# A change to a kernel

A Trainium2 kernel in raw Bass. Each change is traced through the code before it is run; then its result is given, and at the end why.

## The inputs

From the reference program:

~~~python
D_MODEL = 1024
BATCH = 1
SEQ = 512
DEPTH = 1
DEC_BATCH = 8
DEC_SEQ = 16
PAST_LEN = 512
CHUNK = 64
Q_BLOCK = 128
MIX_WIDTH = D_MODEL
SB_HEADS = 8
SB_HEAD_DIM = MIX_WIDTH // 2 // SB_HEADS
SB_WIDTH = SB_HEADS * SB_HEAD_DIM
MLA_HEADS = 8
MLA_NOPE_DIM = 64
MLA_ROPE_DIM = 32
MLA_V_DIM = (MIX_WIDTH - SB_WIDTH) // MLA_HEADS
MLA_WIDTH = MLA_HEADS * MLA_V_DIM
MLA_Q_RANK = 384
MLA_KV_RANK = 256
MLA_QK_DIM = MLA_NOPE_DIM + MLA_ROPE_DIM
MLA_SCALE = MLA_QK_DIM ** -0.5
ROPE_BASE = 10000.0
IN_SPLITS = (SB_WIDTH, 2 * SB_WIDTH, 3 * SB_WIDTH,
             3 * SB_WIDTH + MLA_Q_RANK, 3 * SB_WIDTH + MLA_Q_RANK + MLA_KV_RANK)
IN_WIDTH = 3 * SB_WIDTH + MLA_Q_RANK + MLA_KV_RANK + MLA_ROPE_DIM
PEER_HEADS = 8
PEER_N_KEYS = 128
PEER_N_EXPERTS = PEER_N_KEYS * PEER_N_KEYS
PEER_KEY_DIM = 256
PEER_HALF = PEER_KEY_DIM // 2
PEER_TOPK = 16
PEER_TOKEN_BLOCK = 256
ADA_SCALE = 0.5
NORM_EPS = 1e-6
kernel_name = 'sb_mla_peer_streaming_encoder_step'
def setup_inputs(seed: int = 0) -> dict:
    key = jax.random.key(seed)
    ks = iter(jax.random.split(key, 40))
    f32 = jnp.float32
    def nrm(shape, scale):
        return jax.random.normal(next(ks), shape, f32) * scale
    def gain(shape):
        return 1.0 + 0.02 * jax.random.normal(next(ks), shape, f32)
    L, D = DEPTH, D_MODEL
    return {
        'x_prompt': nrm((BATCH, SEQ, D), 1.0),
        'x_sample': nrm((DEC_BATCH, DEC_SEQ, D), 1.0),
        'c_prompt': nrm((BATCH, D), 1.0),
        'c_sample': nrm((DEC_BATCH, D), 1.0),
        'cache_sb_k': nrm((L, DEC_BATCH, PAST_LEN, SB_HEADS, SB_HEAD_DIM), 1.0),
        'cache_sb_v': nrm((L, DEC_BATCH, PAST_LEN, SB_HEADS, SB_HEAD_DIM), 1.0),
        'cache_mla_ckv': nrm((L, DEC_BATCH, PAST_LEN, MLA_KV_RANK), 1.0),
        'cache_mla_krope': nrm((L, DEC_BATCH, PAST_LEN, MLA_ROPE_DIM), 1.0),
        'w_ada': nrm((L, D, 6 * D), ADA_SCALE * D ** -0.5),
        'b_ada': nrm((L, 6 * D), 0.01),
        'g_mix_pre': gain((L, D)),
        'g_mix_post': gain((L, D)),
        'g_ffn_pre': gain((L, D)),
        'g_ffn_post': gain((L, D)),
        'w_in': nrm((L, D, IN_WIDTH), D ** -0.5),
        'g_q_lat': gain((L, MLA_Q_RANK)),
        'g_kv_lat': gain((L, MLA_KV_RANK)),
        'w_uq': nrm((L, MLA_Q_RANK, MLA_HEADS * MLA_QK_DIM), MLA_Q_RANK ** -0.5),
        'w_uk': nrm((L, MLA_KV_RANK, MLA_HEADS, MLA_NOPE_DIM), MLA_KV_RANK ** -0.5),
        'w_uv': nrm((L, MLA_KV_RANK, MLA_HEADS, MLA_V_DIM), MLA_KV_RANK ** -0.5),
        'g_sb_out': gain((L, SB_WIDTH)),
        'g_mla_out': gain((L, MLA_WIDTH)),
        'w_out': nrm((L, MIX_WIDTH, D), MIX_WIDTH ** -0.5),
        'w_peer_q': nrm((L, D, PEER_HEADS * PEER_KEY_DIM), D ** -0.5),
        'sub_keys_1': nrm((L, PEER_N_KEYS, PEER_HALF), PEER_HALF ** -0.5),
        'sub_keys_2': nrm((L, PEER_N_KEYS, PEER_HALF), PEER_HALF ** -0.5),
        'u_experts': nrm((L, PEER_N_EXPERTS, D), D ** -0.5),
        'v_experts': nrm((L, PEER_N_EXPERTS, D), 1.0),
    }
def setup_inputs(seed=0):
    import zlib
    import numpy as np
    out = dict(_drawn_inputs(seed))
    spreads = {}
    factors = {'g_ffn_post': 8.0, 'g_q_lat': 2.751}
    for name, (base, spread) in spreads.items():
        noise = np.random.default_rng([zlib.crc32(name.encode()), seed]).standard_normal(out[name].shape)
        drawn = base * np.exp(spread * noise) if base else spread * noise
        out[name] = jnp.asarray(drawn.astype(out[name].dtype))
    for name, factor in factors.items():
        out[name] = (out[name] * factor).astype(out[name].dtype)
    return out
~~~

## The kernel

This version passes the check below. Parts that the changes do not touch are left out, as marked.

~~~python
import math
from contextlib import ExitStack
import numpy as np
import concourse.bass as bass
from concourse import mybir
F32 = mybir.dt.float32
U32 = mybir.dt.uint32
BF16 = mybir.dt.bfloat16
F32R = mybir.dt.float32r
ALU = mybir.AluOpType
ACT = mybir.ActivationFunctionType
AX_X = mybir.AxisListType.X
P = 128
D = 1024
KD = D // P
# ... lines 16 to 20 left out
N = SEQ + NSEQ * STEP
# ... lines 22 to 24 left out
GT = 2
DT = NT - GT
DN = DT * P
CHUNK = 64
H = 8
HD = 64
# ... lines 31 to 35 left out
QK = HD + ROPE
LAT = QR + KVR + ROPE
INW = 3 * SBW + LAT
NKEYS = 128
TOPK = 16
# ... lines 41 to 49 left out
HI, LO = 0, 1
PASSES = ((HI, HI), (HI, LO), (LO, HI))
# ... lines 52 to 67 left out
def constant_table():
    t = np.zeros((P, NCONST), np.float32)
    def put(name, a):
        at, n = CCOL[name]
# ... lines 72 to 90 left out
class Step:
    def __init__(self, eng, sem, at=0):
        self.eng, self.sem, self.n = eng, sem, at
# ... lines 94 to 97 left out
    def wait(self, n=None):
        self.eng.wait_ge(self.sem, self.n if n is None else n)
def build(nc, A):
# ... lines 101 to 103 left out
    def sb(name, kb, shape, dt=F32):
        return nc.alloc_sbuf_tensor_at(name, shape, dt, offset=BASE + int(kb * KB))
    def run(phase):
        mine = {}
        def sem(name):
            if name not in mine:
                mine[name] = nc.alloc_semaphore(name)
            return mine[name]
        phase(nc, A, env | {"sem": sem, "env": env})
        nc.clear_and_free_semaphores(list(mine.values()))
        nc.all_engine_barrier()
    with ctx:
        PS = ctx.enter_context(nc.psum_tensor("PS", [P, 8, 512], F32))
        const = sb("const", 0, [P, NCONST])
        C = {k: const[:, a:a + n] for k, (a, n) in CCOL.items()}
        ident = C["ident"]
# ... lines 120 to 128 left out
        env = dict(locals())
# ... lines 130 to 133 left out
def phase_condition_and_project(nc, A, env):
    sb, sem, PS, ident = (env[k] for k in ("sb", "sem", "PS", "ident"))
# ... lines 136 to 140 left out
    win = [[sb(f"win_{'hl'[s]}{i}", 102 + 32 * i + 16 * s, [P, KD * SBW], F32R) for s in (HI, LO)] for i in range(2)]
# ... lines 142 to 180 left out
    with nc.Block() as block:
# ... lines 182 to 218 left out
        def _(act):
# ... lines 220 to 232 left out
            def normed(t):
                if t >= 2:
                    act.wait_ge(xT_psum, 2 * (t - 1))
                act.activation(xn[t % 2][:], x[:, t, :], ACT.Copy, scale=stat[:, 2, t:t + 1]).then_inc(xn_ready, 1)
            def upper(t):
                cols = slice(t * P, (t + 1) * P)
                act.wait_ge(hT_ready, 2 * (t + 1))
                act.activation(hin[HI][:, :, cols], hT[:, :, cols], ACT.Copy).then_inc(h_hi, 1)
            def keys(t):
# ... lines 242 to 245 left out
                act.activation(ktok[t % 2][:], PS[:, t % 2, :], ACT.Copy).then_inc(tok_ready[0], 1)
# ... lines 247 to 252 left out
            def upper_columns(g, i=0):
# ... lines 254 to 258 left out
                act.activation(win[g % 2][HI][:, half(g, i)], raw[:, half(g, i)], ACT.Copy).then_inc(w_hi, 1)
# ... lines 260 to 284 left out
            for t in range(NT):
                act.wait_ge(tok_psum[2], t + 1)
                act.activation(lat[:, t, 0:LAT // 2], PS[:, t % 2, 0:LAT // 2], ACT.Copy).then_inc(tok_ready[2], 1)
            upper_columns(4)
        @block.tensor
        def _(pe):
            pe.wait_ge(const_in, 16)
            pe.wait_ge(vec_in, 16 * len(VECTORS))
            pe.transpose(PS[:, 1, 0:NV], vrow[:], ident[0:NV, 0:NV]).then_inc(small_T, 1)
            pe.wait_ge(c_in, 32)
            pe.transpose(PS[:, 0, 0:NC_ * KD], crow[:], ident[0:NC_ * KD, 0:NC_ * KD]).then_inc(small_T, 1)
# ... lines 296 to 304 left out
            def turn(t):
                pe.wait_ge(xn_ready, t + 1)
                for b in range(2):
                    if t >= 2:
                        pe.wait_ge(hT_ready, 2 * (t - 2) + b + 1)
                    for j in range(4):
                        k = 4 * b + j
                        mm = pe.transpose(PS[:, 4 + 2 * (t % 2) + b, j * P:(j + 1) * P], xn[t % 2][:, k * P:(k + 1) * P], ident)
                    mm.then_inc(xT_psum, 1)
# ... lines 314 to 365 left out
        def _(dve):
# ... lines 367 to 377 left out
            dve.tensor_scalar(stat[:, 1, 0:NT], stat[:, 0, 0:NT], 1.0 / D, EPS, ALU.mult, ALU.add).then_inc(x_rstd, 1)
# ... lines 379 to 395 left out
            def lower(t):
                cols = slice(t * P, (t + 1) * P)
                dve.wait_ge(h_hi, t + 1)
                dve.tensor_tensor(hin[LO][:, :, cols], hT[:, :, cols], hin[HI][:, :, cols], ALU.subtract).then_inc(h_lo, 1)
# ... lines 400 to 439 left out
def phase_latents(nc, A, env):
    sb, sem, PS, C, ident = (env[k] for k in ("sb", "sem", "PS", "C", "ident"))
    vecT, stat, lat, junk, qT = (env[k] for k in ("vecT", "stat", "lat", "junk", "qT"))
    CQ, CK = QR // P, KVR // P
# ... lines 444 to 486 left out
    with nc.Block() as block:
# ... lines 488 to 512 left out
        def _(act):
# ... lines 514 to 521 left out
            for t in range(NT):
                act.activation(lat[:, t, nq:nkv], lat[:, t, nq:nkv], ACT.Copy, scale=stat[:, 5, t:t + 1]).then_inc(qn_ready, 1)
            def latent_columns(t):
# ... lines 525 to 528 left out
                if t < PT:
                    act.activation(kmT[HD:QK, :, t * P:(t + 1) * P], src.unsqueeze(1).broadcast_to((ROPE, H, P)), ACT.Copy).then_inc(kr_evac, 1)
                else:
                    act.activation(krT[:], PS[0:QK, 1, KVR:KVR + P], ACT.Copy).then_inc(kr_evac, 1)
            latent_columns(0)
            for t in range(NT):
# ... lines 535 to 537 left out
                act.activation(qtok[t % 2][:].rearrange("p (a b) -> p a b", a=2), PS[:, 2:4, 0:H * QK // 2], ACT.Copy).then_inc(up_ready, 1)
# ... lines 539 to 541 left out
                act.activation(qmT[:, 0:4, t * P:(t + 1) * P], PS[0:QK, 4, :].rearrange("p (h n) -> p h n", h=4), ACT.Copy).then_inc(qm_ready[0], 1)
            for i in range(0, NITEM, 2):
                act.wait_ge(item_psum[0], i // 2 + 1)
                act.activation(*item_target(i), ACT.Copy).then_inc(item_ready[0], 1)
        @block.tensor
        def _(pe):
            def latents(t):
# ... lines 549 to 561 left out
                pe.transpose(PS[0:QK, 1, KVR:KVR + P], krpad[:, t, :], ident).then_inc(cl_psum, 1)
# ... lines 563 to 615 left out
        def _(dve):
# ... lines 617 to 632 left out
            dve.sem_inc(kr_ready, 1)
# ... lines 634 to 643 left out
            for t in range(NT):
# ... lines 645 to 662 left out
                dve.sem_inc(rot_ready, 1)
# ... lines 664 to 668 left out
def phase_prompt_attention(nc, A, env):
    sb, sem, PS, C, ident = (env[k] for k in ("sb", "sem", "PS", "C", "ident"))
# ... lines 671 to 687 left out
    S = {n: sem("pa_" + n) for n in names}
# ... lines 689 to 693 left out
    with nc.Block() as block:
# ... lines 695 to 705 left out
        def _(act):
# ... lines 707 to 724 left out
            def transposed(r, dst, psum, done, used):
# ... lines 726 to 729 left out
                act.activation(dst[:, 0, 0:i + 1, :], PS[:, 4, 0:W(r)].rearrange("p (k n) -> p k n", n=P), ACT.Copy).then_inc(S[done], 1)
# ... lines 731 to 734 left out
            for r, (i, hp) in enumerate(ROUNDS):
# ... lines 736 to 741 left out
                act.activation(omT[:, hp, i * P:(i + 1) * P], PS[:, 7, 0:P], ACT.Copy).then_inc(S["om_out"], 1)
# ... lines 743 to 746 left out
        def _(pe):
# ... lines 748 to 755 left out
            def mla_scores(r):
# ... lines 757 to 763 left out
                mm.then_inc(S["s_psum"], 1)
# ... lines 765 to 808 left out
        def _(dve):
            def start(r):
                w = W(r)
                dve.wait_ge(S["s_psum"], r + 1)
# ... lines 813 to 839 left out
            for r, (i, hp) in enumerate(ROUNDS):
# ... lines 841 to 849 left out
                dve.tensor_tensor(t2[:, :, 0:w], PS[:, 0:2, 0:w], t2[:, :, 0:w], ALU.subtract).then_inc(S["logit"], 1)
# ... lines 851 to 866 left out
def phase_sample_attention(nc, A, env):
    sb, sem, PS, C, ident = (env[k] for k in ("sb", "sem", "PS", "C", "ident"))
    stat, qT, kT, qmT, ckvT, krT, qabsT, osT, omT = (env[k] for k in ("stat", "qT", "kT", "qmT", "ckvT", "krT", "qabsT", "osT", "omT"))
    KBLK, CQ, CK = PAST // P, SBW // P, KVR // P
# ... lines 871 to 892 left out
    S = {n: sem("sa_" + n) for n in names}
    IN = {n: [sem(f"sa_{n}{i}") for i in range(2)] for n in ("kc_in", "vc_in", "cc_in", "kr_in", "new_in")}
    turn = [S["turn0"], S["turn1"]]
# ... lines 896 to 901 left out
    def loop(eng, body):
        with eng.Fori(0, NSEQ // 2 - 1) as pair:
            body(pair, 0, True, True)
            body(pair, 1, True, True)
        body(NSEQ // 2 - 1, 0, True, False)
        body(NSEQ // 2 - 1, 1, False, False)
# ... lines 908 to 927 left out
    def evacuate_first(eng, copy, mine, i):
        for n in range(KV):
            if (i * KV + n) % 2 == mine:
                eng.wait_ge(S["turned"], i * KV + n + 1)
                copy(*cache_target(n, mine)).then_inc(turn[mine], 1)
    def evacuate(eng, copy, mine, pair, e, ns, caches):
        for n in ns:
            if parity(e, n, caches) == mine:
                eng.wait_ge(S["turned"], piece(pair, e, n, caches) + 1)
                copy(*(weight_target(n, mine) if n < OWN else cache_target(n - OWN, mine))).then_inc(turn[mine], 1)
    with nc.Block() as block:
        @block.sync
        def _(sp):
# ... lines 941 to 955 left out
            with sp.Fori(1, NSEQ // 2) as it:
                for e in range(2):
                    sp.wait_ge(S["turned"], it * (2 * PER) + ((e - 2) * PER + KV))
# ... lines 959 to 973 left out
        def _(act):
# ... lines 975 to 977 left out
            act.sem_inc(turn[0], 1)
            act.sem_inc(S["ol_out"], 1)
# ... lines 980 to 994 left out
            def body(pair, e, more, caches):
# ... lines 996 to 998 left out
                act.activation(olatT[:, :, :, bass.ds(b * STEP, STEP)],
                               PS[:, 7, 0:CK * P].rearrange("p (c h q) -> p c h q", c=CK, h=H), ACT.Copy).then_inc(S["ol_out"], 1)
# ... lines 1001 to 1017 left out
        def _(pe):
            def turn_piece(out, ins, bank, before):
                pe.wait_ge(turn[bank], before)
                for k, (o, i, idn) in enumerate(zip(out, ins, [ident] * len(ins))):
                    mm = pe.transpose(o, i, idn)
                mm.then_inc(S["turned"], 1)
            def cache_pieces(e, count, ns, bank_of, before):
                for n in ns:
                    bank = bank_of(n)
                    if n < CQ:
                        src, arrived, rows, width = kc[e], "kc_in", P, slice(n * P, (n + 1) * P)
                    elif n < CQ + CK:
                        src, arrived, rows, width = cc[e], "cc_in", P, slice((n - CQ) * P, (n - CQ + 1) * P)
                    else:
                        src, arrived, rows, width = kr[e], "kr_in", QK, slice(0, QK)
# ... lines 1033 to 1036 left out
            pe.wait_ge(turn[0], (KV + 1) // 2 + 1)
            pe.wait_ge(turn[1], KV // 2 + 1)
            def scores(b):
# ... lines 1040 to 1052 left out
                pe.matmul(s_new, qrot[:], wide(krT[:, bass.ds(b * STEP, STEP)]), start=False, stop=True).then_inc(S["s_psum"], 1)
            scores(0)
            cache_pieces(1, 16, range(KV), lambda n: (KV + n) % 2, lambda n: (KV + n) // 2 + 1)
            def body(pair, e, more, caches):
                b = pair * 2 + e
                for w, (src, need) in enumerate(((pr, "p_ready"), (t2, "a_ready"))):
# ... lines 1059 to 1067 left out
                    pe.wait_ge(turn[bank], before(pair, e, n, caches) + 1)
                    pe.wait_ge(turn[1 - bank], before(pair, e, n + 1, caches) + 1)
                    if w == 0:
                        pe.wait_ge(IN["new_in"][e], pair * 32 + 32)
# ... lines 1072 to 1077 left out
                    else:
                        pe.wait_ge(IN["vc_in"][e], pair * 16 + 16)
# ... lines 1080 to 1092 left out
            for h in range(H):
                rows = slice((h % 2) * HD, (h % 2 + 1) * HD)
# ... lines 1095 to 1099 left out
        def _(dve):
            def copy(dst, src):
                return dve.tensor_copy(dst, src)
            def queries(b):
                for j in range(2):
                    rows = slice(j * HD, (j + 1) * HD)
# ... lines 1106 to 1109 left out
                dve.tensor_copy(qabs[:].rearrange("p c (h q) -> p c h q", q=STEP), qabsT[:, :, :, bass.ds(b * STEP, STEP)]).then_inc(S["q_ready"], 1)
                dve.tensor_copy(qrot[:].rearrange("p (h q) -> p h q", q=STEP), qmT[:, :, new_cols(b)]).then_inc(S["q_ready"], 1)
            dve.sem_inc(turn[1], 1)
            dve.sem_inc(S["os_out"], 1)
# ... lines 1114 to 1116 left out
            def weights(b, weights_turned):
                dve.wait_ge(S["s_psum"], b + 1)
# ... lines 1119 to 1128 left out
                if weights_turned is not None:
                    dve.wait_ge(S["turned"], weights_turned)
                dve.tensor_tensor_scan(t2[:, ::-1], C["ones"][:, 0:1].broadcast_to((P, KEYS)), t1[:, ::-1], 0.0, ALU.mult, ALU.add).then_inc(S["tail"], 1)
                dve.wait_ge(S["tail"], b + 1)
                dve.tensor_tensor(t2[:], z, t2[:], ALU.subtract).then_inc(S["logit"], 1)
# ... lines 1134 to 1136 left out
            def body(pair, e, more, caches):
# ... lines 1138 to 1145 left out
                for j in range(2):
                    rows = slice(j * HD, (j + 1) * HD)
# ... lines 1148 to 1153 left out
def phase_merge(nc, A, env):
    sb, sem, PS, C, ident = (env[k] for k in ("sb", "sem", "PS", "C", "ident"))
# ... lines 1156 to 1170 left out
    S = {n: sem("mg_" + n) for n in names}
# ... lines 1172 to 1178 left out
    with nc.Block() as block:
# ... lines 1180 to 1194 left out
        def _(act):
            for g, (o, _) in enumerate(groups):
                act.activation(sq[:, g * CW:(g + 1) * CW, :], o[:], ACT.Square).then_inc(S["squared"], 1)
            for i in range(4):
                act.wait_ge(S["row_psum"], i + 1)
                act.activation((gmix, gffn)[i // 2][:, i % 2, :].rearrange("p (b n) -> p b n", b=2),
                               PS[:, 4:6, :] if i % 2 else PS[:, 6:8, :], ACT.Copy).then_inc(S["row_ready"], 1)
# ... lines 1202 to 1216 left out
            for t in range(NT):
# ... lines 1218 to 1222 left out
                act.activation(xn[t % 2][:], x[:, t, :], ACT.Copy, scale=stat[:, 5, t:t + 1]).then_inc(S["xn_ready"], 1)
# ... lines 1224 to 1226 left out
        def _(pe):
# ... lines 1228 to 1258 left out
            def turn(t):
                pe.wait_ge(S["xn_ready"], t + 1)
                if t == 0:
                    pe.wait_ge(S["row_ready"], 4)
                for b in range(2):
                    if t >= 2:
                        pe.wait_ge(S["h_ready"], 2 * (t - 2) + b + 1)
                    for j in range(4):
                        k = 4 * b + j
                        mm = pe.transpose(PS[:, 4 + 2 * (t % 2) + b, j * P:(j + 1) * P], xn[t % 2][:, k * P:(k + 1) * P], ident)
                    mm.then_inc(S["xT_psum"], 1)
# ... lines 1270 to 1286 left out
        def _(dve):
# ... lines 1288 to 1305 left out
            def factor(row, t, squared, var, sqrt, done):
                dve.wait_ge(S[squared], t + 1)
                dve.tensor_scalar(stat[:, row, t:t + 1], stat[:, row, t:t + 1], 1.0 / D, EPS, ALU.mult, ALU.add).then_inc(S[var], 1)
# ... lines 1309 to 1332 left out
def phase_keys(nc, A, env):
    sb, sem, PS, C, ident = (env[k] for k in ("sb", "sem", "PS", "C", "ident"))
# ... lines 1335 to 1338 left out
    SHORT = TOPK // 2
# ... lines 1340 to 1361 left out
    names = "sk_psum sk_ready q_ready s_psum s_ready topped ranked gate_exp gates sel_psum sel_ready0 sel_ready1 h_psum h_turned hot_ready hot_used picking picked step".split()
    S = {n: sem("pk_" + n) for n in names}
    S["q_psum"] = env["q_psum"]
    skey_raw = env["skey_raw"]
    with nc.Block() as block:
# ... lines 1367 to 1370 left out
        def _(pool):
# ... lines 1372 to 1375 left out
            for t in range(NT - 1):
                pool.wait_ge(S["hot_ready"], t + 1)
                sync(pool.tensor_tensor(hot[:], hot[:], topf[t % 2][:].unsqueeze(3).broadcast_to((P, NQ, TOPK, TOPK)), ALU.mult))
                src = hot
                for half in halves:
                    w = half.shape[2]
                    ins = pool.tensor_tensor(half[:], src[:, :, 0:w, :], src[:, :, w:2 * w, :], ALU.add)
                    if src is hot:
                        ins.then_inc(S["hot_used"], 1)
                        pool.wait_ge(S["hot_used"], t + 1)
# ... lines 1386 to 1395 left out
        def _(act):
            act.wait_ge(S["sk_psum"], 1)
            act.activation(skey[:].rearrange("p i n -> p (i n)"), PS[:, 7, 0:2 * P], ACT.Copy).then_inc(S["sk_ready"], 1)
            def queries(t, g):
                act.wait_ge(S["q_psum"], t * (NQ // 4) + g + 1)
                if t >= 2:
                    act.wait_ge(S["s_psum"], 4 * (t - 1))
                act.activation(qp[t % 2][:, 4 * g:4 * g + 4, :], PS[:, g % 2, :].rearrange("p (m n) -> p m n", m=4), ACT.Copy
                               ).then_inc(S["q_ready"], 1)
            for t in range(NT):
                queries(t, 0)
                for g in range(4):
# ... lines 1408 to 1411 left out
                    act.wait_ge(S["s_psum"], 4 * t + g + 1)
                    act.activation(sc[t % 2][:, 4 * g:4 * g + 4, :], PS[:, 2 + g, :].rearrange("p (m e) -> p m e", e=NKEYS),
                                   ACT.Copy).then_inc(S["s_ready"], 1)
            for n in range(2 * GT):
                t, b = divmod(n, 2)
                act.wait_ge(S["h_psum"], n + 1)
                act.activation(htok[:, t, b * 512:(b + 1) * 512], PS[:, b, :], ACT.Copy).then_inc(S["h_turned"], 1)
            act.wait_ge(S["ranked"], NT)
            act.activation(pick[:, :, 2, :], pick[:, :, 2, :], ACT.Exp).then_inc(S["gate_exp"], 1)
            for t in range(1, DT, 2):
                act.wait_ge(S["sel_psum"], t + 1)
                act.activation(sel[:, :, t * P:(t + 1) * P], PS[:, 7, 0:3 * P].rearrange("p (i n) -> p i n", i=3), ACT.Copy
                               ).then_inc(S["sel_ready1"], 1)
        @block.tensor
        def _(pe):
            pe.wait_ge(env["sk_in"], 32)
            for i in range(2):
                mm = pe.transpose(PS[:, 7, i * P:(i + 1) * P], skey_raw[:, i, :], ident)
# ... lines 1430 to 1442 left out
            for t in range(NT):
                queries(t, 0)
                for g in range(4):
# ... lines 1446 to 1455 left out
                    mm.then_inc(S["s_psum"], 1)
            pe.wait_ge(S["q_ready"], NT * (NQ // 4))
            for n in range(2 * GT):
# ... lines 1459 to 1461 left out
                for j in range(4):
                    mm = pe.transpose(PS[:, b, j * P:(j + 1) * P], hT[:, 4 * b + j, t * P:(t + 1) * P], ident)
                mm.then_inc(S["h_psum"], 1)
            pe.wait_ge(S["gates"], 1)
            for t in range(DT):
                if t >= 2:
                    pe.wait_ge(S[f"sel_ready{t % 2}"], t // 2)
                for i in range(3):
                    mm = pe.transpose(PS[:, 6 + t % 2, i * P:(i + 1) * P], pick[:, GT + t, i, :], ident)
                mm.then_inc(S["sel_psum"], 1)
        @block.vector
        def _(dve):
# ... lines 1474 to 1477 left out
            def top16(values, width, out, index, rows):
                spare = rest[:, 0:NQ * width].rearrange("p (m e) -> p m e", m=NQ)
                for m in rows:
                    step(dve.max(out[:, m, 0:8], values[:, m, :]))
                step.wait()
                for m in rows:
# ... lines 1484 to 1486 left out
                for m in rows:
                    step(dve.max(out[:, m, 8:16], spare[:, m, :]))
                step.wait()
                for m in rows:
# ... lines 1491 to 1493 left out
            for t in range(NT):
                for g in range(4):
                    dve.wait_ge(S["s_ready"], 4 * t + g + 1)
                    ins = top16(sc[t % 2], NKEYS, top, topi, range(4 * g, 4 * g + 4))
# ... lines 1498 to 1505 left out
                rows = cand[:, :, TOPK:TOPK + (SHORT - 1) * SHORT].rearrange("p h (a b) -> p h a b", b=SHORT)
                step(dve.tensor_tensor(rows, one[:, :, 1:SHORT].unsqueeze(3).broadcast_to((P, H, SHORT - 1, SHORT)),
# ... lines 1508 to 1516 left out
                dve.tensor_tensor(pick[:, t, 2, :].rearrange("p (h k) -> p h k", h=H), best[:], peak.unsqueeze(2).broadcast_to((P, H, TOPK)),
                                  ALU.subtract).then_inc(S["ranked"], 1)
# ... lines 1519 to 1525 left out
                sync(dve.tensor_tensor(work[:, 1, :], place[:], work[:, 1, :], ALU.subtract))
                sync(dve.tensor_scalar(rank[:, :, 1, :], by_head(work[:, 1, :]), 0.0, None, ALU.max))
                if t:
                    dve.wait_ge(S["hot_used"], t)
                if t == NT - 1:
                    dve.wait_ge(S["picked"], NT - 1)
                dve.tensor_tensor(hot[:], rank[:].rearrange("p h i k -> p (h i) k").unsqueeze(2).broadcast_to((P, NQ, TOPK, TOPK)),
                                  slot[:].unsqueeze(1).broadcast_to((P, NQ, TOPK, TOPK)), ALU.is_equal).then_inc(S["hot_ready"], 1)
            dve.wait_ge(S["hot_ready"], NT)
# ... lines 1535 to 1549 left out
            dve.tensor_tensor(gate, gate, totals.unsqueeze(3).broadcast_to((P, NT, H, TOPK)), ALU.mult).then_inc(S["gates"], 1)
            dve.wait_ge(S["gates"], 1)
            dve.tensor_copy(egate[:], pick[:, 0:GT, 2, :])
            number = work[:].rearrange("p i n -> p (i n)").rearrange("p (t n) -> p t n", t=GT)
            sync(dve.scalar_tensor_tensor(out=number, in0=pick[:, 0:GT, 0, :], scalar=float(NKEYS), in1=pick[:, 0:GT, 1, :],
# ... lines 1555 to 1559 left out
TB = 64
PARTS = 4
SLOTS = GT * H * TOPK
LAG = 2 * TOPK
AHEAD = 3
def gather_order():
    steps = [("u", k) for k in range(LAG)]
    for k in range(SLOTS):
        steps.append(("v", k))
        if k + LAG < SLOTS:
            steps.append(("u", k + LAG))
    return steps
def gather(pool, A, eidx, steps, rows, row_in, n):
    kind, k = steps[n]
    t, j = divmod(k, H * TOPK)
    slot = n % len(rows)
    pool.indirect_dma_start(out=rows[slot][:], out_offset=None, in_=A["u_experts" if kind == "u" else "v_experts"][0],
# ... lines 1577 to 1582 stand in the diff
    first = [sb(f"first{i}", 66 + 2 * i, [P, G, NKEYS]) for i in range(G)]
    second = [sb(f"second{i}", 74 + 2 * i, [P, G, NKEYS]) for i in range(G)]
    h = [sb("h_hi", 82, [P, KD, DN], F32R), sb("h_lo", 94, [P, KD, DN], F32R)]
    dense = hT[:, :, GT * P:N]
# ... lines 1587 to 1604 stand in the diff
                body(pair * (2 * PB) + i * G + (e * PB + g), g, e, i * (G * G) + g * G, pair * (2 * TB) + i * (G * G) + (e * TB + g * G),
                     last and g == G - 1)
        def block_of_tokens(pair, e, last):
            if edge:
                edge(pair, e)
            with eng.Fori(0, INNER - int(last)) as i:
                groups(pair, e, i, False)
            if last:
                groups(pair, e, INNER - 1, True)
        with eng.Fori(0, BLOCKS // 2 - 1) as pair:
# ... lines 1615 to 1621 stand in the diff
            for i in range(len(u)):
                sp.dma_start(u[i][:], A["u_experts"][0, i * P:(i + 1) * P, :]).then_inc(u_in, 16)
            sp.wait_ge(h_split, 2)
            for i in range(2):
                sp.dma_start(vraw[i][:], A["v_experts"][0, i * P:(i + 1) * P, :]).then_inc(v_in[i], 16)
            for b in range(BLOCKS - 1):
# ... lines 1628 to 1636 stand in the diff
            pool.tensor_copy(h[0][:], dense).then_inc(h_split, 1)
            pool.wait_ge(h_split, 1)
            pool.tensor_tensor(h[1][:], dense, h[0][:], ALU.subtract).then_inc(h_split, 1)
            pool.wait_ge(h_split, 2)
            for n in range(AHEAD):
                gather(pool, A, eidx, steps, rows, row_in, n)
        @block.vector
        def _(dve):
            def body(n, g, e, at, token, last):
                dve.wait_ge(S["hot_used"], n + 1)
                dve.tensor_tensor(first[g][:, 0:G - 1, :], C["iota"].unsqueeze(1).broadcast_to((P, G - 1, NKEYS)),
                                  sel[:, 0, bass.ds(token, G - 1)].unsqueeze(2).broadcast_to((P, G - 1, NKEYS)), ALU.is_equal
                                  ).then_inc(S["marked"], 1)
                col = bass.ds(token + (G - 1), 1)
                dve.tensor_scalar(first[g][:, G - 1, :], C["iota"], sel[:, 0, col], sel[:, 2, col], ALU.is_equal, ALU.mult)
# ... lines 1652 to 1658 stand in the diff
            def body(n, g, e, at, token, last):
                pe.wait_ge(S["hot_ready"], n + 1)
# ... lines 1661 to 1669 stand in the diff
            for e in range(2):
# ... lines 1671 to 1676 stand in the diff
                    ins = act.activation(first[g][:, j, :], first[g][:, j, :], ACT.Copy, scale=sel[:, 2, bass.ds(token + j, 1)])
                ins.then_inc(S["weighed"], 1)
            def body(n, g, e, at, token, last):
# ... lines 1680 to 1686 stand in the diff
def phase_experts(nc, A, env):
    sb, sem, PS, ident = (env[k] for k in ("sb", "sem", "PS", "ident"))
    x, h, u, gffn, stat = (env[k] for k in ("x", "h", "u", "gffn", "stat"))
    eidx, egate, htok, vraw, rows, v_in, row_in, steps = (env[k] for k in ("eidx", "egate", "htok", "vraw", "rows", "v_in", "row_in", "steps"))
    NCH = NEXP // P
    QUAD = 4
    NQUAD = NCH // QUAD
# ... lines 1694 to 1701 stand in the diff
    a = [[sb(f"a_{'hl'[s]}{i}", 170 + 3 * i + 1.5 * s, [P, DN], F32R) for s in (HI, LO)] for i in range(2)]
    R = len(rows)
    LATE = 5
    dots = sb("dots", 16.5, [P, GT, H * TOPK])
    y = [vacc[:, t, :] for t in range(GT)] + [sb(f"yo{i}", 106 + 4 * i, [P, D])[:] for i in range(DT)]
    junk = htok[:, 0, :]
    names = ("uT_psum uT_hi uT_lo s_psum gelu weighed a_hi a_lo v_hi v_lo f_psum f_sq f_var f_sqrt f_rstd scaled "
             "y_ready dotted dot_gelu weight summed").split()
    S = {n: sem("ex_" + n) for n in names}
    u_in = [sem(f"ex_u_in{i}") for i in range(UR)]
    g_in = [sem(f"ex_g_in{i}") for i in range(2)]
    y_out = sem("ex_y_out")
    y_dram = [A["y_p"][0, t * P:(t + 1) * P, :] for t in range(PT)] + [A["y_s"].rearrange("b q d -> (b q) d")]
    PER = len(steps) // NCH
    assert PER * NCH == len(steps)
    first_done = steps.index(("v", H * TOPK - 1)) // PER + 1
    gelu_in = {steps.index(("u", TOPK * g + TOPK - 1)) // PER + 1: g for g in range(SLOTS // TOPK)}
    def dense_result(t):
        return PS[:, 2 + 2 * (t - GT):4 + 2 * (t - GT), :]
    def result(t):
        return vacc[:, t, :].rearrange("p (b n) -> p b n", b=2) if t < GT else dense_result(t)
    def quads(eng, body):
        body(0, True, False)
        with eng.Fori(1, NQUAD - 1) as i:
            body(i, False, False)
        body(NQUAD - 1, False, True)
    with nc.Block() as block:
        @block.sync
        def _(sp):
            def body(i, first, last):
                for q in range(QUAD):
                    if not first:
                        sp.wait_ge(S["uT_psum"], i * (2 * QUAD) + 2 * (q + 1 - UR))
                        sp.dma_start(u[q][:], A["u_experts"][0, bass.ds(i * (QUAD * P) + q * P, P), :]).then_inc(u_in[q], 16)
                    if first and q == 0:
                        sp.wait_ge(env["gates_stored"][0], 16 * (BLK // 2 + 1))
# ... lines 1738 to 1743 stand in the diff
                    sp.dma_start(vraw[q % 2][:], A["v_experts"][0, bass.ds(i * (QUAD * P) + q * P, P), :]).then_inc(v_in[q % 2], 16)
            def gates(i, e, first):
                if first:
                    for part in env["gates_parts"][1:]:
                        sp.wait_ge(part, 16)
                else:
                    sp.wait_ge(S["weighed"], i * QUAD)
                sp.dma_start(gt[e][:], A["gates"][0:BLK, :, bass.ds(i * QUAD + QUAD, QUAD), :].rearrange("b p c n -> p b c n")
                             ).then_inc(g_in[e], 16)
            body(0, True, False)
            gates(0, 1, True)
            with sp.Fori(0, NQUAD // 2 - 1) as j:
                for e in range(2):
                    body(j * 2 + (e + 1), False, False)
                    gates(j * 2 + (e + 1), e, False)
            body(NQUAD - 1, False, True)
# ... lines 1760 to 1764 left out
        def _(pool):
            def fetch(n):
                if n == LATE:
                    for part in env["gates_parts"]:
                        pool.wait_ge(part, 16)
                if n >= R:
                    was, w = steps[n - R]
                    pool.wait_ge(S["dotted" if was == "u" else "summed"], w + 1)
                gather(pool, A, eidx, steps, rows, row_in, n)
            for n in range(AHEAD, R - PER):
                fetch(n)
            for q in range(NCH):
                for n in range(PER * q + R - PER, min(PER * (q + 1) + R - PER, len(steps))):
# ... lines 1778 to 1783 left out
                pool.tensor_tensor(act_by_block, act_by_block, gt[e][:, :, c, :], ALU.mult).then_inc(S["weighed"], 1)
        @block.scalar
        def _(act):
            def turned(q, b):
                act.wait_ge(S["uT_psum"], 2 * q + b + 1)
                act.activation(uT[q % 2][HI][:, 4 * b:4 * b + 4, :], PS[:, 0, :].rearrange("p (k n) -> p k n", k=4), ACT.Copy
                               ).then_inc(S["uT_hi"], 1)
            def activated(g):
                t, hd = divmod(g, H)
                act.wait_ge(S["dotted"], TOPK * (g + 1))
                cols = dots[:, t, hd * TOPK:(hd + 1) * TOPK]
                act.activation(cols, cols, ACT.Gelu).then_inc(S["dot_gelu"], 1)
            def squared(t):
                if t < GT:
                    act.wait_ge(S["summed"], (t + 1) * H * TOPK)
                else:
                    act.wait_ge(S["f_psum"], NCH)
                if t:
                    act.wait_ge(S["f_sq"], t)
                act.activation(junk.rearrange("p (b n) -> p b n", b=2), result(t), ACT.Square, accum_out=stat[:, 0, t:t + 1]
                               ).then_inc(S["f_sq"], 1)
# ... lines 1805 to 1813 stand in the diff
                if q == first_done + 1:
                    rooted(0)
                if q + 1 < NCH:
                    turned(q + 1, 0)
                if q in gelu_in:
                    activated(gelu_in[q])
                act.wait_ge(v_in[q % 2], 16 * (q // 2 + 1))
                if q >= 2:
                    act.wait_ge(S["f_psum"], q - 1)
                act.activation(v[q % 2][HI][:], vraw[q % 2][:], ACT.Copy).then_inc(S["v_hi"], 1)
                act.wait_ge(S["s_psum"], q + 1)
                if q >= 2:
                    act.wait_ge(S["a_lo"], q - 1)
                act.activation(gl[q % 2][:], PS[:, 1, 0:DN], ACT.Gelu).then_inc(S["gelu"], 1)
                if q + 1 < NCH:
                    turned(q + 1, 1)
                act.wait_ge(S["weighed"], q + 1)
                act.activation(a[q % 2][HI][:], gl[q % 2][:], ACT.Copy).then_inc(S["a_hi"], 1)
# ... lines 1832 to 1835 left out
        def _(pe):
            def turn(i, q, b, first, first_of_all=False):
                if b == 0 and not (first and q < UR):
                    pe.wait_ge(u_in[q % UR], i * 16 + 16 * (q // UR))
                if not first_of_all:
                    pe.wait_ge(S["uT_lo"], i * (2 * QUAD) + 2 * q + b)
                for j in range(4):
                    k = 4 * b + j
                    mm = pe.transpose(PS[:, 0, j * P:(j + 1) * P], u[q % UR][:, k * P:(k + 1) * P], ident)
                mm.then_inc(S["uT_psum"], 1)
            def hidden(i, q, fresh):
                if not fresh:
                    pe.wait_ge(S["gelu"], i * QUAD + q)
                for k in range(KD):
                    if k % (KD // 2) == 0:
                        pe.wait_ge(S["uT_lo"], i * (2 * QUAD) + 2 * q + 1 + k // (KD // 2))
                    for w, m in PASSES:
                        mm = pe.matmul(PS[:, 1, 0:DN], uT[q % 2][w][:, k, :], h[m][:, k, :],
                                       start=k == 0 and (w, m) == PASSES[0], stop=k == KD - 1 and (w, m) == PASSES[-1])
                mm.then_inc(S["s_psum"], 1)
            def outputs(i, q, fresh, final):
                pe.wait_ge(S["v_lo"], i * QUAD + q + 1)
                pe.wait_ge(S["a_lo"], i * QUAD + q + 1)
                for t in range(DT):
                    for w in (HI, LO):
                        for b in range(2):
                            for m in (HI, LO) if w == HI else (HI,):
                                mm = pe.matmul(PS[:, 2 + 2 * t + b, :], a[q % 2][w][:, t * P:(t + 1) * P], v[q % 2][m][:, b * 512:(b + 1) * 512],
# ... lines 1864 to 1883 stand in the diff
            def turned(q, b):
                dve.wait_ge(S["uT_hi"], 2 * q + b + 1)
                dve.tensor_tensor(uT[q % 2][LO][:, 4 * b:4 * b + 4, :], PS[:, 0, :].rearrange("p (k n) -> p k n", k=4),
                                  uT[q % 2][HI][:, 4 * b:4 * b + 4, :], ALU.subtract).then_inc(S["uT_lo"], 1)
            def gathered(n):
                kind, k = steps[n]
                t, j = divmod(k, H * TOPK)
                row = rows[n % R]
                if kind == "u":
                    dve.wait_ge(row_in[n % R], 16 * (n // R + 1))
                    dve.scalar_tensor_tensor(out=row[:], in0=row[:], scalar=1.0, in1=htok[:, t, :], op0=ALU.mult, op1=ALU.mult,
                                             accum_out=dots[:, t, j:j + 1]).then_inc(S["dotted"], 1)
                    return
                if k % TOPK == 0:
                    g = k // TOPK
                    head = slice(j, j + TOPK)
# ... lines 1900 to 1902 left out
                dve.wait_ge(row_in[n % R], 16 * (n // R + 1))
                if j == 0:
                    dve.tensor_scalar(vacc[:, t, :], row[:], egate[:, t, j:j + 1], None, ALU.mult).then_inc(S["summed"], 1)
                else:
                    dve.wait_ge(S["summed"], k)
                    dve.scalar_tensor_tensor(out=vacc[:, t, :], in0=row[:], scalar=egate[:, t, j:j + 1], in1=vacc[:, t, :],
                                             op0=ALU.mult, op1=ALU.add).then_inc(S["summed"], 1)
            def variance(t):
                dve.wait_ge(S["f_sq"], t + 1)
                dve.tensor_scalar(stat[:, 0, t:t + 1], stat[:, 0, t:t + 1], 1.0 / D, EPS, ALU.mult, ALU.add).then_inc(S["f_var"], 1)
            def finish(t):
                dve.wait_ge(S["f_sqrt"], t + 1)
                dve.reciprocal(stat[:, 1, t:t + 1], stat[:, 0, t:t + 1]).then_inc(S["f_rstd"], 1)
                dve.wait_ge(S["f_rstd"], t + 1)
                dve.scalar_tensor_tensor(out=y[t].rearrange("p (b n) -> p b n", b=2), in0=result(t), scalar=stat[:, 1, t:t + 1],
                                         in1=gffn[:, int(t >= PT), :].rearrange("p (b n) -> p b n", b=2),
# ... lines 1919 to 1926 stand in the diff
                gathered(PER * q)
                gathered(PER * q + 1)
                dve.wait_ge(S["v_hi"], q + 1)
                dve.tensor_tensor(v[q % 2][LO][:], vraw[q % 2][:], v[q % 2][HI][:], ALU.subtract).then_inc(S["v_lo"], 1)
                if q + 1 < NCH:
                    turned(q + 1, 1)
                gathered(PER * q + 2)
                gathered(PER * q + 3)
                dve.wait_ge(S["a_hi"], q + 1)
                dve.tensor_tensor(a[q % 2][LO][:], gl[q % 2][:], a[q % 2][HI][:], ALU.subtract).then_inc(S["a_lo"], 1)
                if q == first_done:
                    variance(0)
                if q == first_done + 1:
                    finish(0)
            for t in range(1, NT):
                variance(t)
# ... lines 1943 to 1946 left out
_OUTS = [("y_p", (1, SEQ, D)), ("y_s", (NSEQ, STEP, D)),
# ... lines 1948 to 1950 left out
def declare(nc, arrays):
    dram = {}
    for name in _INS + ["table"]:
        a = arrays[name]
        dram[name] = nc.dram_tensor(f"in_{name}", a.shape, mybir.dt.from_np(a.dtype), kind="ExternalInput").ap()
    for name, shape in _OUTS:
        dram[name] = nc.dram_tensor(f"out_{name}", shape, F32, kind="ExternalOutput").ap()
    dram["gates"] = nc.dram_tensor("gates", (N // TB, NKEYS, NKEYS, TB), F32).ap()
# ... lines 1959 to 1969 left out
~~~

## The check

Each version is built for the chip and then run in the instruction-level simulator with its race detector on. The run must end, and the outputs must be finite and agree with the reference within bounds. A version can fail by a data race, a semaphore race, a deadlock, NaN or inf, wrong values, a read of memory that it has not written, or a refusal by the build. The simulator fills memory that was never written with NaN and refuses most reads of bytes that still belong to an earlier tile. The race detector takes semaphore waits and drains, with what follows from them, as order. Queue order serves between TensorE's matmuls and transposes, except in the row-tile case below; on another engine it does not order a compute instruction's write after an earlier compute instruction's read, whatever the distance. It also counts as data races, when nothing orders them, two engines on one PSUM bank and 32-partition quadrant, reads included; two matmuls from different row tiles of one tiling mode into one bank and quadrant; and two Pool instructions in which different Q7 cores both read or both write the same 16 partitions, the cores being counted from each operand's start partition. A wait on an engine's compute instruction covers its earlier compute instructions. Most reads of SBUF or PSUM bytes last written under another tensor's name are refused, padding included.

## Change 1, to the kernel above

~~~diff
--- before.py
+++ after.py
@@ -1577,6 +1577,7 @@
                             in_offset=bass.IndirectOffsetOnAxis(ap=eidx[:, t, j:j + 1], axis=0)).then_inc(row_in[slot], 16)
 def phase_gates(nc, A, env):
     sb, sem, PS, C, sel = (env[k] for k in ("sb", "sem", "PS", "C", "sel"))
+    ident = env["ident"]
     hT = env["hT"]
     stage = [sb(f"stage{i}", 138 + 32 * i, [P, NKEYS, TB]) for i in range(2)]
     G = 4
@@ -1587,18 +1588,20 @@
     u = [sb(f"u{i}", 106 + 4 * i, [P, D]) for i in range(4)]
     vraw = [sb(f"vraw{i}", 46 + 4 * i, [P, D]) for i in range(2)]
     rows = [sb(f"rows{i}", at, [P, D]) for i, at in enumerate((54, 58, 62, 10, 203, 176, 180, 184, 188, 192, 196))]
+    uT = [[sb(f"uT_{'hl'[s]}{i}", (130, 146)[i] + 4 * s, [P, KD, P], F32R) for s in (HI, LO)] for i in range(2)]
     v_in = [nc.alloc_semaphore(f"v_in{i}") for i in range(2)]
     row_in = [nc.alloc_semaphore(f"row_in{i}") for i in range(len(rows))]
     parts = [nc.alloc_semaphore(f"gates_part{i}") for i in range(PARTS)]
     steps = gather_order()
     eidx = env["eidx"]
-    env["env"].update(h=h, u=u, vraw=vraw, rows=rows, v_in=v_in, row_in=row_in, steps=steps, gates_parts=parts)
+    env["env"].update(h=h, u=u, vraw=vraw, rows=rows, v_in=v_in, row_in=row_in, steps=steps, gates_parts=parts, uT=uT, stage=stage)
     h_split, u_in = sem("gt_h_split"), sem("gt_u_in")
-    S = {n: sem("gt_" + n) for n in "marked hot_ready weighed hot_used table_ready".split()}
+    S = {n: sem("gt_" + n) for n in "marked hot_ready weighed hot_used table_ready uT_psum uT_hi uT_lo hidden".split()}
     stored = [nc.alloc_semaphore(f"gates_stored{i}") for i in range(2)]
     env["env"].update(gates_stored=stored)
     BLOCKS, INNER = DN // TB, TB // (G * G)
     PB = INNER * G
+    LAST = BLOCKS // 2 - 1
     def loop(eng, body, edge=None):
         def groups(pair, e, i, last):
             for g in range(G):
@@ -1615,7 +1618,7 @@
             for e in range(2):
                 block_of_tokens(pair, e, False)
         for e in range(2):
-            block_of_tokens(BLOCKS // 2 - 1, e, e == 1)
+            block_of_tokens(LAST, e, e == 1)
     with nc.Block() as block:
         @block.sync
         def _(sp):
@@ -1628,9 +1631,8 @@
                 sp.wait_ge(S["table_ready"], (b + 1) * PB + G)
                 sp.dma_start(A["gates"][b], stage[b % 2][:]).then_inc(stored[b % 2], 16)
             sp.wait_ge(S["table_ready"], BLOCKS * PB + G)
-            for i in range(PARTS):
-                keys = slice(i * NKEYS // PARTS, (i + 1) * NKEYS // PARTS)
-                sp.dma_start(A["gates"][BLOCKS - 1, :, keys, :], stage[1][:, keys, :]).then_inc(parts[i], 16)
+            keys = slice(0, NKEYS // PARTS)
+            sp.dma_start(A["gates"][BLOCKS - 1, :, keys, :], stage[1][:, keys, :]).then_inc(parts[0], 16)
             sp.wait_ge(u_in, 16 * len(u))
         @block.gpsimd
         def _(pool):
@@ -1652,7 +1654,13 @@
                 dve.tensor_tensor(second[g][:], C["iota"].unsqueeze(1).broadcast_to((P, G, NKEYS)),
                                   sel[:, 1, bass.ds(token, G)].unsqueeze(2).broadcast_to((P, G, NKEYS)), ALU.is_equal
                                   ).then_inc(S["hot_ready"], 1)
-            loop(dve, body)
+            def edge(pair, e):
+                if e == 1 and pair is LAST:
+                    for b in range(2):
+                        dve.wait_ge(S["uT_hi"], b + 1)
+                        dve.tensor_tensor(uT[0][LO][:, 4 * b:4 * b + 4, :], PS[:, 2 + b, :].rearrange("p (k n) -> p k n", k=4),
+                                          uT[0][HI][:, 4 * b:4 * b + 4, :], ALU.subtract).then_inc(S["uT_lo"], 1)
+            loop(dve, body, edge)
         @block.tensor
         def _(pe):
             pe.sem_inc(S["hot_used"], G)
@@ -1661,9 +1669,25 @@
                 pe.wait_ge(S["weighed"], n + 1)
                 pe.wait_ge(S["table_ready"], n + 1)
                 for j in range(G):
-                    mm = pe.matmul(PS[:, g, j * NKEYS:(j + 1) * NKEYS], second[g][:, j, :], first[g][:, j, :], start=True, stop=True)
+                    mm = pe.matmul(PS[:, 4 + g, j * NKEYS:(j + 1) * NKEYS], second[g][:, j, :], first[g][:, j, :], start=True, stop=True)
                 mm.then_inc(S["hot_used"], 1)
-            loop(pe, body)
+            def edge(pair, e):
+                if e == 0 and pair is LAST:
+                    pe.wait_ge(u_in, 16 * len(u))
+                    for b in range(2):
+                        for j in range(4):
+                            k = 4 * b + j
+                            mm = pe.transpose(PS[:, 2 + b, j * P:(j + 1) * P], u[0][:, k * P:(k + 1) * P], ident)
+                        mm.then_inc(S["uT_psum"], 1)
+            loop(pe, body, edge)
+            pe.wait_ge(h_split, 2)
+            pe.wait_ge(S["uT_lo"], 2)
+            for k in range(KD):
+                for w, m in PASSES:
+                    mm = pe.matmul(PS[:, 1, 0:DN], uT[0][w][:, k, :], h[m][:, k, :],
+                                   start=k == 0 and (w, m) == PASSES[0], stop=k == KD - 1 and (w, m) == PASSES[-1])
+            mm.then_inc(S["hidden"], 1)
+            pe.wait_ge(S["hidden"], 1)
         @block.scalar
         def _(act):
             act.sem_inc(S["table_ready"], G)
@@ -1671,6 +1695,11 @@
                 act.sem_inc(stored[e], 16)
             def edge(pair, e):
                 act.wait_ge(stored[e], pair * 16 + 16)
+                if e == 0 and pair is LAST:
+                    for b in range(2):
+                        act.wait_ge(S["uT_psum"], b + 1)
+                        act.activation(uT[0][HI][:, 4 * b:4 * b + 4, :], PS[:, 2 + b, :].rearrange("p (k n) -> p k n", k=4), ACT.Copy
+                                       ).then_inc(S["uT_hi"], 1)
             def weigh(n, g, token):
                 act.wait_ge(S["marked"], n + 1)
                 for j in range(G - 1):
@@ -1680,7 +1709,7 @@
                 if not last:
                     weigh(n + 1, (g + 1) % G, token + G)
                 act.wait_ge(S["hot_used"], n + G + 1)
-                act.activation(stage[e][:, :, bass.ds(at, G)], PS[:, g, :].rearrange("p (n i) -> p i n", n=G),
+                act.activation(stage[e][:, :, bass.ds(at, G)], PS[:, 4 + g, :].rearrange("p (n i) -> p i n", n=G),
                                ACT.Copy).then_inc(S["table_ready"], 1)
             weigh(0, 0, 0)
             loop(act, body, edge)
@@ -1694,8 +1723,8 @@
     BLK = DN // TB
     UR = len(u)
     assert UR == QUAD
-    uT = [[sb(f"uT_{'hl'[s]}{i}", 138 + 8 * i + 4 * s, [P, KD, P], F32R) for s in (HI, LO)] for i in range(2)]
-    vacc = sb("vacc", 130, [P, GT, D])
+    uT, stage = env["uT"], env["stage"]
+    vacc = sb("vacc", 138, [P, GT, D])
     v = [[sb(f"v_{'hl'[s]}{i}", 66 + 8 * i + 4 * s, [P, D], F32R) for s in (HI, LO)] for i in range(2)]
     gt = [sb(f"gt{i}", 154 + 6 * i, [P, BLK, QUAD, TB]) for i in range(2)]
     gl = [sb(f"gl{i}", 166 + 1.5 * i, [P, DN]) for i in range(2)]
@@ -1738,6 +1767,9 @@
                         sp.wait_ge(env["gates_stored"][1], 16 * (BLK // 2))
                         sp.wait_ge(env["gates_parts"][0], 16)
                         sp.dma_start(gt[0][:], A["gates"][0:BLK, :, 0:QUAD, :].rearrange("b p c n -> p b c n")).then_inc(g_in[0], 16)
+                        for part in range(1, PARTS):
+                            keys = slice(part * NKEYS // PARTS, (part + 1) * NKEYS // PARTS)
+                            sp.dma_start(A["gates"][BLK - 1, :, keys, :], stage[1][:, keys, :]).then_inc(env["gates_parts"][part], 16)
                     if first and q < 2:
                         continue
                     sp.wait_ge(S["v_lo"], i * QUAD + q - 1)
@@ -1805,9 +1837,9 @@
             def rooted(t):
                 act.wait_ge(S["f_var"], t + 1)
                 act.activation(stat[:, 0, t:t + 1], stat[:, 0, t:t + 1], ACT.Sqrt).then_inc(S["f_sqrt"], 1)
+            act.sem_inc(S["uT_hi"], 2)
             act.wait_ge(env["gates_stored"][0], 16 * (BLK // 2 + 1))
-            turned(0, 0)
-            turned(0, 1)
+            act.wait_ge(env["gates_parts"][0], 16)
             for q in range(NCH):
                 if q == first_done:
                     squared(0)
@@ -1864,20 +1896,20 @@
                                                start=fresh and (w, m) == (HI, HI), stop=final and w == LO)
                 mm.then_inc(S["f_psum"], 1)
             def body(i, first, last):
-                if first:
-                    turn(0, 0, 0, True, True)
-                    turn(0, 0, 1, True)
                 for q in range(QUAD):
                     more = not (last and q == QUAD - 1)
                     if more:
                         turn(i, q + 1, 0, first)
-                    hidden(i, q, first and q == 0)
+                    if not (first and q == 0):
+                        hidden(i, q, False)
                     if more:
                         turn(i, q + 1, 1, first)
                     if not (first and q == 0):
                         outputs(i - 1 if q == 0 else i, (q - 1) % QUAD, first and q == 1, False)
                 if last:
                     outputs(i, QUAD - 1, False, True)
+            pe.sem_inc(S["uT_psum"], 2)
+            pe.sem_inc(S["s_psum"], 1)
             quads(pe, body)
         @block.vector
         def _(dve):
@@ -1919,8 +1951,7 @@
                                          op0=ALU.mult, op1=ALU.mult).then_inc(S["scaled"], 1)
                 dve.wait_ge(S["scaled"], t + 1)
                 dve.tensor_tensor(y[t], y[t], x[:, t, :], ALU.add).then_inc(S["y_ready"], 1)
-            turned(0, 0)
-            turned(0, 1)
+            dve.sem_inc(S["uT_lo"], 2)
             for q in range(NCH):
                 if q + 1 < NCH:
                     turned(q + 1, 0)
~~~

### Trace

1. The hunks, in order.
 - `phase_gates` takes `ident`, allocates `uT` at 130 and 146, and exports `uT` and `stage`. It adds the semaphores `uT_psum uT_hi uT_lo hidden` and the name `LAST`.
 - The sync queue stores only part 0 of block 5 in gates.
 - DVE gains an edge that writes `uT[0][LO]` from banks 2 and 3.
 - PE moves the group matmuls to banks 4..7. It gains an edge that transposes `u[0]` into banks 2 and 3, and a tail of hidden matmuls into bank 1.
 - ACT gains the evacuation to `uT[0][HI]` and reads banks 4+g.
 - In experts, `vacc` moves from 130 to 138 and `uT` comes from env. SP stores parts 1..3, and ACT waits for part 0.
 - The first turns and `hidden(0)` become `sem_inc`s on ACT, PE and DVE.

2. Sizes. N=640, NT=5, DT=3, DN=384, BLOCKS=6, INNER=4, PB=16, LAST=2. `stage0` covers 138..170 and `stage1` 170..202. `uT[0]` covers 130..138, `uT[1]` 146..154 and `vacc` 138..146. In experts `gt` covers 154..166, `gl` 166..169 and `a` 170..176.

3. Does `pair is LAST` select the right block? Inside `Fori(0, 2)` the pair is a loop value, never the int object, so the edge adds nothing there. The calls after it pass `LAST` itself, so each edge is emitted once, before n=64 (e=0) or before n=80 (e=1).

4. Can the edges deadlock?
 - PE at n=64 waits `u_in` 64, which is four loads at the head of the sync queue, with no dependence on ACT. It then transposes and raises `uT_psum` to 1 and 2.
 - ACT reaches its edge after evacuating group 63. It waits `stored[0]` 48, which is the initial 16 plus blocks 0 and 2, whose stores need table_ready counts 20 and 52, both already reached. It then waits `uT_psum` 1 and 2.
 - DVE reaches its edge after n=79, which needed `hot_used` 80, that is matmul 75, so ACT is already past its own edge.
 - PE's tail waits `h_split` 2 from Pool and `uT_lo` 2 from DVE. Pool's two operations on `dense` depend on neither.
 No cycle.

5. PSUM in gates. Could two engines meet in one bank?
 - Bank 2: PE writes, ACT reads after `uT_psum` 1, DVE reads after `uT_hi` 1. Bank 3 is the same with 2. While ACT reads bank 2, PE may write bank 3, which is a different bank.
 - Groups use banks 4..7. PE waits `table_ready` n+1 (initial 4, so evacuation n-4) and ACT waits `hot_used` n+5, so the old handshake carries over with matching indices on both sides.
 - Bank 1 is touched only by the hidden matmuls, 384 columns, within 512. Their first matmul has start, which clears that bank's bits only.
 The DVE subtract has one PSUM input and one SBUF input, and ACT and DVE write fp32r to SBUF, so both are legal.

6. Is 130..138 free during gates? The printed lines put `u` at 106..122, `stage` from 138, `h` at 82..106, and `first` and `second` at 66..82. The places of `sel`, `htok` and `hT` are left out. `hT` fits 46..66, because `vraw` and `rows[0..2]` there wait for `h_split`. `vacc` held 130..138 in experts, where `htok`, `x`, `gffn`, `eidx` and `egate` are live, so none of those is there. Only `sel` (4.5 KiB) stays unlocated. `rows[3]` at 10 not being gathered before experts fits `sel` lying there, but no printed line settles it.

7. `uT[1]` and `vacc` lie in `stage0`. Who frees those bytes? The last reader is the store of block 4. ACT waits `gates_stored[0]` 64, which is 16 plus blocks 0, 2 and 4, before `turned(1, 0)` writes `uT[1][HI]`. DVE's first data instruction is in `turned(1, 0)` after `uT_hi` 3, which ACT raises only after that wait. `vacc` is first written at step 33, the first "v" being n=32 at q=8, later on the same DVE. The removed DVE waits on `uT_hi` 1 and 2 carried the same order, and count 3 replaces it.

8. Parts 1..3 are now stored in experts, reading `stage1` 178..202. Who overwrites those bytes?
 - `rows[5]` at 176 through `rows[10]` at 196: `fetch(5)` is the first, and `n == LATE` waits every part at 16. Fetches 3 and 4 go to 10 and 203.
 - `a` at 170..176 lies in part 0's 170..178. ACT waits `gates_parts[0]` before anything there, and DVE's `a[LO]` follows `a_hi`.
 - `gl` and `gt` are in `stage0`. SP itself waits stored 64 before the `gt[0]` load.
 The bytes read were last written as `stage1`, the name the read uses. They were complete: SP waited `table_ready` 100 in gates, and the phase barrier follows.

9. DRAM. The load of `gt[0]` reads keys 0..3, all in part 0, which SP waited for. The in-flight stores cover keys 32..127, disjoint. `gates(0, 1, True)` reads keys 4..7 after waiting parts 1..3, so later loads by SP are ordered too. Pool's wait on the parts has SP as producer, and nothing ahead of SP's issue depends on Pool.

10. Experts counts. `uT_psum` starts at 2, `uT_hi` at 2, `uT_lo` at 2 and `s_psum` at 1, each raised by the engine that raises it later.
 - PE `turn(0, 1, 0)` waits `uT_lo` 2: met. It writes bank 0 and gives `uT_psum` 3.
 - ACT waits 3, giving `uT_hi` 3. DVE gives `uT_lo` 3. PE `turn(0, 1, 1)` waits 3.
 - ACT at q=0 waits `s_psum` 1, reads bank 1 and raises `gelu` 1. `hidden(0, 1)` waits `gelu` 1 and `uT_lo` 3, 4.
 - `outputs(0, 0)` runs at q=1 with fresh true, as before.
 - Middle trip i=1, q=0: SP waits `uT_psum` 8-6=2, met at once, and reloads `u[0]`. Its only reader was the gates transpose, finished before the barrier.
 - Last: `outputs(31, 3)` is unchanged.

11. Does a sequencer increment stand in for unfinished work? The Trainium skill's PSUM page says a sequencer-only increment is no completion signal for the engine. Here the real matmuls carry `then_inc(S["hidden"], 1)` and PE waits for it in gates, so bank 1 is final before the barrier. `turned(2, 0)` overwrites `uT[0]` after those reads for the same reason.

12. Clearing. The new gt semaphores are each waited at full value: `uT_psum` 2 by ACT, `uT_hi` 2 by DVE, `uT_lo` 2 and `hidden` 1 by PE. `u_in` 64 is waited by PE and SP. The parts semaphores are not in `mine`, so experts can go on using them.

13. Values. Chunk 0's hidden result uses `u[0]`, rows 0..127, with the same PASSES and start/stop flags. `u[1..3]` still serve q=1..3.

14. Weighing. No count, bank or lifetime fails on the printed lines. The riskiest new access is the late read of `stage1` in experts, closed by `if n == LATE` with its waits on all parts and by ACT's wait on part 0. The residue is the unseen place of `sel` against 130..138. The forecast is a pass.

Verdict before the run: it passes the check (chance of passing: 85 in 100).

### Result

The version passed the check.

## Why change 1 passed

A near version deadlocked:

~~~text
DeadlockException: Deadlock detected!
simulate(): machine quiescent with 7 timeline(s) still parked — deadlock:
  Core 0: DVE waits for ACT, ACT waits for DVE.
  The program has branches, so an instruction said to be still to come may never run.
  Core 0: DVE is stuck at I-7787 (TensorTensor, kernel.py:1661): gt_uT_hi (Sem125) is 0 and must be >= 1. ACT I-8669 (Activation, kernel.py:1701) would add 1, but comes 12 instructions after I-16247, where ACT is stuck; 1 more instruction would add to it.
[cut]
~~~

From that version to this one:

~~~diff
--- before.py
+++ after.py
@@ -1696,5 +1696,5 @@
             def edge(pair, e):
                 act.wait_ge(stored[e], pair * 16 + 16)
-                if e == 1 and pair is LAST:
+                if e == 0 and pair is LAST:
                     for b in range(2):
                         act.wait_ge(S["uT_psum"], b + 1)
~~~

The riskiest place is the three-engine hand-off before the last two blocks. PE transposes before group 64. ACT copies at `if e == 0 and pair is LAST:`, also before group 64. DVE subtracts at `if e == 1 and pair is LAST:`, before group 80.

The code decides the rule. In each `body` but the last group's, ACT calls `weigh(n + 1, ...)` before evacuating group n, and this waits for `marked` n+2. ACT therefore reaches its e=0 edge only after `marked` 65, from DVE's group 64. DVE can supply that, since its own edge is 16 groups later. When DVE waits for `uT_hi`, ACT can already have raised it.

The near version put ACT's copy at e=1. ACT must first run `body` for group 79, whose `weigh(80)` needs `marked` 81. DVE marks group 80 only after its edge, where it waits for `uT_hi` 1. The message shows that cycle: DVE stuck with `gt_uT_hi` at 0, and ACT stuck at I-16247, 12 instructions before the activation that would add 1. The cut text does not name ACT's semaphore; `gt_marked` is likely. Moving ACT's edge to e=0 breaks the cycle.

On a chip. No chip run of this version is shown, and a pass in the simulator leaves that open.

The trace in hindsight. The forecast was right. Step 4 decided it: DVE's group 79 needs `hot_used` 80, which is the initial 4 plus matmuls 0..75, and those need ACT's weighing past its edge at group 64. The recounted values hold: `stored[0]` 48, `table_ready` 20 and 52. Step 4 is incomplete, though: it never looks at ACT's look-ahead `weigh(n + 1, ...)`, so ACT's need for `marked` 65 before its edge goes unchecked, and that look-ahead is what closed the near version's cycle. Step 6 rested on left-out lines for the place of `sel` and inferred that of `hT`; the pass settles, for the simulator, that no clash at 130..138 is reported.

To carry over. When a hand-off between engines is inserted into a software-pipelined loop, list what each engine must finish before its insertion point, look-ahead work for the next group included, and check that the engine supplying it is not already waiting at its own insertion point.
